# A change to a kernel

A Trainium2 kernel in raw Bass. Each change is traced through the code before it is run; then its result is given, and at the end why.

## The inputs

From the reference program:

~~~python
D_MODEL = 1024
BATCH = 1
SEQ = 512
DEPTH = 2
N_A = DEPTH // 2
N_B = DEPTH - N_A
N_HEADS = 16
HEAD_DIM = D_MODEL // N_HEADS
CONV_W = 31
FFN_DIM = 2816
FFN_CONV_W = 3
PLE_DIM = 256
Q_BLOCK = 128
LN_EPS = 1e-5
DN_ALPHA = (2.0 * DEPTH) ** 0.25
DN_BETA = (8.0 * DEPTH) ** -0.25
D_MIX = D_MODEL
GLA_HEADS = 4
GLA_DK = 64
GLA_DV = 128
GLA_WIDTH = GLA_HEADS * GLA_DV
GLA_KEY_WIDTH = GLA_HEADS * GLA_DK
GLA_GATE_RANK = 16
GLA_GATE_TEMP = 16.0
GLA_CHUNK = 64
MLA_HEADS = 4
MLA_NOPE = 128
MLA_ROPE = 64
MLA_QK = MLA_NOPE + MLA_ROPE
MLA_DV = 128
MLA_WIDTH = MLA_HEADS * MLA_DV
MLA_Q_RANK = 256
MLA_KV_RANK = 128
ROPE_THETA = 10000.0
EPS = 1e-6
IN_SPLITS = (GLA_KEY_WIDTH, GLA_KEY_WIDTH, GLA_WIDTH, GLA_GATE_RANK, GLA_WIDTH,
             MLA_Q_RANK, MLA_KV_RANK, MLA_ROPE, MLA_WIDTH)
D_IN = sum(IN_SPLITS)
_drawn_inputs = setup_inputs
def setup_inputs(seed=0):
    out = dict(first_inputs(seed))
    for name, value in second_inputs(seed + 1).items():
        if name != "x":
            out[name + "_2"] = value
    return out
def setup_inputs(seed=0):
    import zlib
    import numpy as np
    out = dict(_drawn_inputs(seed))
    spreads = {}
    factors = {'a_pw1_b': 4.223,
     'a_dw_b': 3.973,
     'a_ln_g': 7.214,
     'a_ln_b': 8.0,
     'ffn_conv_b': 6.864,
     'b_gla_gate_2': 8.0,
     'gla_norm_g_2': 4.676,
     'mla_q_norm_g_2': 8.0,
     'mla_kv_norm_g_2': 8.0,
     'q_head_g_2': 8.0,
     'k_head_g_2': 8.0}
    for name, (base, spread) in spreads.items():
        noise = np.random.default_rng([zlib.crc32(name.encode()), seed]).standard_normal(out[name].shape)
        drawn = base * np.exp(spread * noise) if base else spread * noise
        out[name] = __import__('jax').numpy.asarray(drawn.astype(out[name].dtype))
    for name, factor in factors.items():
        out[name] = (out[name] * factor).astype(out[name].dtype)
    return out
~~~

## The kernel

This version passes the check below. Parts that the changes do not touch are left out, as marked.

~~~python
from contextlib import ExitStack
import concourse.bass as bass
from concourse import mybir
ALU = mybir.AluOpType
ACT = mybir.ActivationFunctionType
AX = mybir.AxisListType
F32 = mybir.dt.float32
FR = mybir.dt.float32r
BF = mybir.dt.bfloat16
I32 = mybir.dt.int32
S = 512
D = 1024
KD = 8
FT = 22
NU = 8
RAW, SLOTS, AHEAD = 4, 4, 3
ALPHA = 4.0 ** 0.25
TAPS = 31
PE_TAPS = 12
NEG = -1e30
def grouped(mat, nk, cols, g):
    out = []
    for c0 in range(0, len(cols), g):
        out += [(mat, k, c) for k in range(nk) for c in cols[c0:c0 + g]]
    return out
def ffn_order(layer):
    out = []
    for f in range(FT):
        out += [(f"up{layer}", k, f) for k in range(KD)] + [(f"gate{layer}", k, f) for k in range(KD)]
    return out
def weight_order():
    o = []
    def align():
        while len(o) % 4:
            o.append(None)
    for f in range(8):
        o.extend([("pw1", k, f) for k in range(KD)] + [("pw1", k, 8 + f) for k in range(KD)])
    o += grouped("pw2", KD, list(range(8)), 4)
    for layer in range(2):
        if layer == 1:
            o += grouped("wq", KD, list(range(8)), 4)
            o += grouped("wk", KD, list(range(8)), 4)
            align()
            for half in range(2):
                o += [("wv", k, 4 * half + c) for k in range(KD) for c in range(4)]
            o += grouped("wo", KD, list(range(8)), 1)
        for f0 in range(0, 8, 2):
            o += grouped(f"pg{layer}", KD, [f0, f0 + 1], 2)
            o += grouped(f"pp{layer}", 2, [f0, f0 + 1], 2)
        o += ffn_order(layer)
        o += grouped(f"down{layer}", FT, list(range(8)), 1)
    for layer in range(2):
        align()
        o += grouped(f"in{layer}", KD, list(range(4)), 4)
        o += grouped(f"in{layer}", KD, list(range(4, 8)), 4)
        align()
        o += [(f"in{layer}", k, 8 + c) for k in range(KD) for c in range(4)]
        o += grouped(f"in{layer}", KD, list(range(12, 20)), 1)
        o += grouped(f"uq{layer}", 2, list(range(8)), 1)
        o += grouped(f"ukv{layer}", 1, list(range(4)), 1)
        align()
        o += [(f"ukv{layer}", 0, 4 + c) for c in range(4)]
        o += grouped(f"out{layer}", KD, list(range(8)), 1)
    while len(o) % NU:
        o.append(None)
    return o
def param_order():
    o = [("b1", 16), ("dww", 8 * TAPS), ("dwb", 8), ("lng", 8), ("lnb", 8), ("b2", 8)]
    for i in range(2):
        o += [(f"mixg{i}", 8), (f"mixb{i}", 8), (f"fcw{i}", 3 * FT), (f"fcb{i}", FT),
              (f"fg{i}", 8), (f"fb{i}", 8), (f"ng{i}", 8), (f"bgg{i}", 2), (f"glag{i}", 1),
              (f"mqg{i}", 2), (f"mkvg{i}", 1), (f"qgn{i}", 1), (f"qga{i}", 1), (f"qgb{i}", 1),
              (f"kgn{i}", 1), (f"kga{i}", 1), (f"kgb{i}", 1)]
    at, n = {}, 0
    for name, w in o:
        at[name] = n
        n += w
    return at, n
CONST = {"ident": (0, 128), "ones": (128, 128), "tri": (256, 128), "msb": (384, 128), "mml": (512, 128),
         "mgl": (640, 128), "scan": (768, 512), "invf": (1280, 1), "sgn": (1281, 1), "mhalf": (1282, 8),
         "one": (1290, 1), "epsr": (1291, 1)}
NCONST = 1292
class Queue:
    def __init__(self):
        self.items = {e: [] for e in ("pe", "act", "dve", "pool", "sp")}
        self.count = {}
    def put(self, eng, fn, *deps, inc=True, sem=None, by=1):
        sem = sem or eng
        tok = None
        if inc:
            self.count[sem] = self.count.get(sem, 0) + by
            tok = (sem, self.count[sem])
        self.items[eng].append((fn, flat(deps), sem if inc else None, by))
        return tok
    def last(self):
        return [(e, self.count[e]) for e in ("pe", "act", "dve", "pool") if e in self.count]
    def emit(self, eng, e, sems):
        seen = {}
        for fn, deps, sem, by in self.items[eng]:
            for s, v in deps:
                if seen.get(s, 0) < v:
                    e.wait_ge(sems[s], v)
                    seen[s] = v
            ins = fn(e)
            if sem is not None:
                ins.then_inc(sems[sem], by)
def flat(deps):
    out = []
    for d in deps:
        if d is None:
            continue
        if isinstance(d, tuple) and len(d) == 2 and isinstance(d[0], str):
            out.append(d)
        else:
            out += flat(d)
    need = {}
    for s, v in out:
        need[s] = max(need.get(s, 0), v)
    return list(need.items())
class Buf:
    def __init__(self, t, free=()):
        self.t = t
        self.free = list(free)
def build(nc, a, out):
    q = Queue()
    ctx = ExitStack()
    par, npar = param_order()
    order = weight_order()
    nunit = len(order) // NU
    def sb(stack, name, shape, dt=F32):
        return stack.enter_context(nc.sbuf_tensor(name, shape, dt))
    with ctx:
        bank = [Buf(ctx.enter_context(nc.psum_tensor(f"bank{i}", [128, 512], F32))) for i in range(8)]
        cst = sb(ctx, "cst", [128, NCONST])
        prm = sb(ctx, "prm", [128, npar])
        identb = sb(ctx, "identb", [128, 128], BF)
        msb = sb(ctx, "msb", [128, 128], BF)
        mml = sb(ctx, "mml", [128, 128], BF)
        trir = sb(ctx, "trir", [128, 128], FR)
        onesr = sb(ctx, "onesr", [128, 128], FR)
        X = sb(ctx, "X", [128, KD, S])
        XH = sb(ctx, "XH", [128, KD, S], FR)
        XL = sb(ctx, "XL", [128, KD, S], FR)
        wraw = [Buf(sb(ctx, f"wraw{i}", [128, NU * 128])) for i in range(RAW)]
        wh = [Buf(sb(ctx, f"wh{i}", [128, NU * 128], FR)) for i in range(SLOTS)]
        wl = [sb(ctx, f"wl{i}", [128, NU * 128], FR) for i in range(SLOTS)]
        st = sb(ctx, "st", [128, 48])
        def C(name, rows=slice(0, 128)):
            o, n = CONST[name]
            return cst[rows, o:o + n]
        def P(name, j=0, rows=slice(0, 128)):
            return prm[rows, par[name] + j:par[name] + j + 1]
        def act(o, i, f, *deps, bias=None, scale=None, accum=None):
            kw = {}
            if bias is not None:
                kw["bias"] = bias
            if scale is not None:
                kw["scale"] = scale
            if accum is not None:
                kw["accum_out"] = accum
            return q.put("act", lambda e: e.activation(o, i, f, **kw), *deps)
        def stt(o, i0, s, i1, op0, op1, *deps):
            return q.put("dve", lambda e: e.scalar_tensor_tensor(out=o, in0=i0, scalar=s, in1=i1,
                                                                  op0=op0, op1=op1), *deps)
        def tt(o, i0, i1, op, *deps, eng="dve"):
            return q.put(eng, lambda e: e.tensor_tensor(o, i0, i1, op), *deps)
        def ts(o, i0, s1, s2, op0, op1, *deps, eng="dve"):
            if op1 is None:
                return q.put(eng, lambda e: e.tensor_scalar(o, i0, s1, None, op0), *deps)
            return q.put(eng, lambda e: e.tensor_scalar(o, i0, s1, s2, op0, op1), *deps)
        def cp(o, i, *deps, eng="dve"):
            return q.put(eng, lambda e: e.tensor_copy(o, i), *deps)
        def mm(o, l, r, start, stop, *deps, inc=False):
            return q.put("pe", lambda e: e.matmul(o, l, r, start=start, stop=stop, skip_group_check=True),
                         *deps, inc=inc)
        def dma(sem, o, i, *deps, eng="sp"):
            return q.put(eng, lambda e: e.dma_start(o, i), *deps, sem=sem, by=16)
        def split(h, l, x, *deps, hi="act"):
            if hi == "act":
                t = act(h, x, ACT.Copy, *deps)
            else:
                t = cp(h, x, *deps)
            return tt(l, x, h.bitcast(F32), ALU.subtract, t, *deps)
        t_c = dma("d_c", cst[:, :], a["consts"])
        t_x = dma("d_x", X[:, :, :], a["xt"].rearrange("p (k n) -> p k n", k=KD))
        t_p = dma("d_p", prm[:, :], a["params"])
        ready = {}
        state = {"pos": 0, "made": 0, "read": 0}
        def read_unit(u):
            r = wraw[u % RAW]
            ready[("raw", u)] = dma(f"d_w{u % RAW}", r.t[:, :], a["wstream"][u], r.free)
        def make_unit(u):
            r, h, l = wraw[u % RAW], wh[u % SLOTS], wl[u % SLOTS]
            t1 = act(h.t[:, :], r.t[:, :], ACT.Copy, ready[("raw", u)], h.free)
            t2 = tt(l[:, :], r.t[:, :], h.t[:, :].bitcast(F32), ALU.subtract, t1, ready[("raw", u)], h.free)
            r.free = [t1, t2]
            ready[u] = t2
        def ensure(u):
            while state["made"] <= min(u + AHEAD, nunit - 1):
                n = state["made"]
                while state["read"] <= min(n + RAW - 1, nunit - 1):
                    read_unit(state["read"])
                    state["read"] += 1
                make_unit(n)
                state["made"] += 1
# ... lines 206 to 218 left out
        def skip():
            p = state["pos"]
            if p % NU == 0:
                ensure(p // NU)
            state["pos"] += 1
            if state["pos"] % NU == 0:
                wh[(p // NU) % SLOTS].free = [("pe", q.count["pe"])]
        def group(mat, nk, cols, banks, rhs, n=S):
            toks = []
            for k in range(nk):
                xh, xl, dep = rhs(k)
                for c, b in zip(cols, banks):
                    h, l, wd, ends, slot = take((mat, k, c))
                    o = b.t[:, 0:n]
                    last = k == nk - 1
                    mm(o, h, xh, k == 0, False, wd, dep, b.free if k == 0 else None)
                    mm(o, h, xl, False, False)
                    t = mm(o, l, xh, False, last, inc=last or ends)
                    if ends:
                        slot.free = [t]
                    if last:
                        toks.append(t)
            return toks
        nb = [0]
        def banks(n, pool=6):
            got = [bank[(nb[0] + i) % pool] for i in range(n)]
            nb[0] += n
            return got
        def linear(mat, nk, cols, g, rhs, evac, pool=6):
            for c0 in range(0, len(cols), g):
                cc = cols[c0:c0 + g]
                bb = banks(len(cc), pool)
                for c, b, t in zip(cc, bb, group(mat, nk, cc, bb, rhs)):
                    b.free = [evac(c, b.t, t)]
        def token_major(mat, nk, c0, bb, lhs):
            toks = []
            for k in range(nk):
                h, l, wd, ends, slot = take((mat, k, c0), 4)
                xh, xl, dep = lhs(k)
                for i, b in enumerate(bb):
                    ts_ = slice(i * 128, (i + 1) * 128)
                    last = k == nk - 1
                    mm(b.t[:, :], xh[:, ts_], h, k == 0, False, wd, dep, b.free if k == 0 else None)
                    mm(b.t[:, :], xl[:, ts_], h, False, False)
                    t = mm(b.t[:, :], xh[:, ts_], l, False, last, inc=last or (ends and i == 3))
                    if last:
                        toks.append(t)
                if ends:
                    slot.free = [t]
            return toks
        class Ring:
            def __init__(self, stack, name, n, shape, dt=F32, free=()):
                self.b = [Buf(sb(stack, f"{name}{i}", shape, dt), free) for i in range(n)]
                self.n = 0
            def get(self):
                self.n += 1
                return self.b[(self.n - 1) % len(self.b)]
        tmp = Ring(ctx, "tmp", 4, [128, S])
        sqr = Ring(ctx, "sqr", 2, [128, S])
        t_idb = act(identb[:, :], C("ident"), ACT.Copy, t_c)
        act(msb[:, :], C("msb"), ACT.Copy, t_c)
        act(mml[:, :], C("mml"), ACT.Copy, t_c)
        cp(trir[:, :], C("tri"), t_c)
        t_ones = cp(onesr[:, :], C("ones"), t_c)
        t_cb = [("act", q.count["act"]), t_ones]
        class Stats:
            def __init__(self, centred=True):
                self.c = centred
                self.b = bank[6]
                self.n = 0
            def add(self, x, dep):
                s = sqr.get()
                t2 = act(s.t[:, :], x, ACT.Square, dep, s.free)
                first = self.n == 0
                for j in range(4):
                    if self.c:
                        mm(self.b.t[:, j:j + 1], x[:, j * 128:(j + 1) * 128], C("ones")[:, 0:1],
                           first and j == 0, False, dep, t_c, self.b.free if first else None)
                for j in range(4):
                    self.t = mm(self.b.t[:, 4 + j:5 + j], s.t[:, j * 128:(j + 1) * 128], C("ones")[:, 0:1],
                                first and j == 0 and not self.c, False, t2, t_c,
                                self.b.free if first else None, inc=(j == 3))
                s.free = [self.t]
                self.n += 1
            def done(self, n, eps):
                m, v, r, nm = st[:, 0:4], st[:, 4:8], st[:, 8:12], st[:, 12:16]
                inv = 1.0 / n
                if self.c:
                    t = ts(m, self.b.t[:, 0:4], inv, None, ALU.mult, None, self.t)
                    t1 = stt(v, m, -1.0, m, ALU.mult, ALU.mult, t)
                    t1 = stt(v, self.b.t[:, 4:8], inv, v, ALU.mult, ALU.add, t1)
                    t1 = ts(v, v, 0.0, eps, ALU.max, ALU.add, t1)
                else:
                    t1 = ts(v, self.b.t[:, 4:8], inv, eps, ALU.mult, ALU.add, self.t)
                tr = q.put("pool", lambda e: e.tensor_tensor(r, v, C("mhalf")[:, 0:4], ALU.pow), t1, t_c)
                da = tmp.get()
                idb = C("ident").unsqueeze(1).broadcast_to([128, 4, 128])
                t2 = tt(da.t[:, :].rearrange("p (j n) -> p j n", j=4), idb,
                        r.unsqueeze(2).broadcast_to([128, 4, 128]), ALU.mult, tr, da.free)
                ta = mm(bank[6].t[:, :], C("ones"), da.t[:, :], True, True, t2, t1, inc=True)
                da.free = [ta]
                self.tb = None
                if self.c:
                    t3 = stt(nm, m, -1.0, r, ALU.mult, ALU.mult, tr)
                    db = tmp.get()
                    t4 = tt(db.t[:, :].rearrange("p (j n) -> p j n", j=4), idb,
                            nm.unsqueeze(2).broadcast_to([128, 4, 128]), ALU.mult, t3, db.free)
                    self.tb = mm(bank[7].t[:, :], C("ones"), db.t[:, :], True, True, t4, bank[7].free, inc=True)
                    db.free = [self.tb]
                self.ta = ta
                return ta
        def normalise(sx, src, dst, dh, dl, g, b, func=ACT.Identity, free=()):
            toks = []
            for f in range(KD):
                u = tmp.get()
                t = tt(u.t[:, :], src(f), bank[6].t[:, :], ALU.mult, sx.ta, u.free)
                t = tt(u.t[:, :], u.t[:, :], bank[7].t[:, :], ALU.add, t, sx.tb)
                tb = t
                t1 = act(dst(f), u.t[:, :], func, t, free, bias=P(b, f), scale=P(g, f))
                u.free = [t1]
                toks.append(split(dh(f), dl(f), dst(f), t1, free))
            bank[6].free = [tb]
            bank[7].free = [tb]
            return toks
        xa = lambda f: X[:, f, :]
        xh = lambda f: XH[:, f, :]
        xl = lambda f: XL[:, f, :]
        ph = ExitStack()
        Y = sb(ph, "Y", [128, KD, S])
        GH = sb(ph, "GH", [128, KD, S], FR)
        GL = sb(ph, "GL", [128, KD, S], FR)
        PAD = TAPS - 1
        cr = Ring(ph, "cin", 2, [128, PAD + S])
        chr_ = Ring(ph, "cinh", 2, [128, PAD + S], FR)
        clr = Ring(ph, "cinl", 2, [128, PAD + S], FR)
        accr = Ring(ph, "acc", 2, [128, S])
        dgh = Ring(ph, "dgh", 4, [128, 128], FR)
        dgl = Ring(ph, "dgl", 4, [128, 128], FR)
        for b in cr.b:
            b.free = [q.put("dve", lambda e, b=b: e.memset(b.t[:, 0:PAD], 0.0))]
        ensure(0)
        xt = [split(xh(k), xl(k), xa(k), t_x) for k in range(KD)]
        rx = lambda k: (xh(k), xl(k), xt[k])
        s1 = Stats()
        taps = []
        def pe_taps():
            for f, ci, ch, cl, tsp, b, dv in taps:
                for n in range(PE_TAPS):
                    k = TAPS - 1 - n
                    dh_, dl_ = dgh.get(), dgl.get()
                    t1 = act(dh_.t[:, :], C("ident"), ACT.Copy, dh_.free, t_c, t_p, scale=P("dww", f * TAPS + k))
                    t2 = stt(dl_.t[:, :], C("ident"), P("dww", f * TAPS + k), dh_.t[:, :].bitcast(F32), ALU.mult,
                             ALU.subtract, t1, dl_.free)
                    mm(b.t[:, :], dh_.t[:, :], ch.t[:, k:k + S], n == 0, False, t2, tsp, b.free)
                    mm(b.t[:, :], dh_.t[:, :], cl.t[:, k:k + S], False, False)
                    t = mm(b.t[:, :], dl_.t[:, :], ch.t[:, k:k + S], False, n == PE_TAPS - 1, inc=True)
                    dh_.free = [t]
                    dl_.free = [t]
                ch.free = [t]
                cl.free = [t]
                dv(t)
            taps.clear()
        for f in range(8):
            ba, bg = banks(2)
            ta, = group("pw1", KD, [f], [ba], rx)
            tg, = group("pw1", KD, [8 + f], [bg], rx)
            if taps:
                pe_taps()
            sg = tmp.get()
            t = act(sg.t[:, :], bg.t[:, :], ACT.Sigmoid, tg, sg.free, t_p, bias=P("b1", 8 + f))
            bg.free = [t]
            ci, ch, cl = cr.get(), chr_.get(), clr.get()
            tc_ = stt(ci.t[:, PAD:], ba.t[:, :], P("b1", f), sg.t[:, :], ALU.add, ALU.mult, t, ta, ci.free)
            ba.free = [tc_]
            sg.free = [tc_]
            tsp = split(ch.t[:, :], cl.t[:, :], ci.t[:, :], tc_, ch.free, cl.free)
            nv = TAPS - PE_TAPS
            accs = [accr.get(), accr.get()]
            last = [None, None]
            for k in range(nv):
                j = k % 2
                ac = accs[j]
                w = P("dww", f * TAPS + k)
                src = ci.t[:, k:k + S]
                if k == 0:
                    last[j] = ts(ac.t[:, :], src, w, P("dwb", f), ALU.mult, ALU.add, tc_, ac.free)
                elif k == 1:
                    last[j] = ts(ac.t[:, :], src, w, None, ALU.mult, None, tc_, ac.free)
                else:
                    last[j] = stt(ac.t[:, :], src, w, ac.t[:, :], ALU.mult, ALU.add, last[j])
            ci.free = [last[0], last[1], tsp]
            t = tt(Y[:, f, :], accs[0].t[:, :], accs[1].t[:, :], ALU.add, last)
            accs[0].free = [t]
            accs[1].free = [t]
            bt, = banks(1)
            def dv(tp, f=f, bt=bt, t=t):
                t = tt(Y[:, f, :], Y[:, f, :], bt.t[:, :], ALU.add, t, tp)
                bt.free = [t]
                s1.add(Y[:, f, :], t)
            taps.append((f, ci, ch, cl, tsp, bt, dv))
        pe_taps()
        s1.done(D, 1e-5)
        ty = normalise(s1, lambda f: Y[:, f, :], lambda f: Y[:, f, :], lambda f: GH[:, f, :],
                       lambda f: GL[:, f, :], "lng", "lnb", ACT.Silu)
        s2 = Stats()
        def evac_mix(c, b, t):
            u = tmp.get()
            t1 = act(u.t[:, :], b[:, :], ACT.Identity, t, u.free, bias=P("b2", c))
            t2 = stt(xa(c), xa(c), ALPHA, u.t[:, :], ALU.mult, ALU.add, t1)
            u.free = [t2]
            s2.add(xa(c), t2)
            return t1
        linear("pw2", KD, list(range(8)), 4, lambda k: (GH[:, k, :], GL[:, k, :], ty[k]), evac_mix)
        s2.done(D, 1e-5)
        xt = normalise(s2, xa, xa, xh, xl, "mixg0", "mixb0")
        rx = lambda k: (xh(k), xl(k), xt[k])
        ph.close()
        def ffn(layer, xt, over):
            ph = ExitStack()
            HH = sb(ph, f"HH{layer}", [128, FT, S], FR)
            HL = sb(ph, f"HL{layer}", [128, FT, S], FR)
            pth = HH[:, FT - 2:FT, :]
            ptl = HL[:, FT - 2:FT, :]
            tp = []
            for k in range(2):
                pt = tmp.get()
                t = dma(f"d_p{layer}{k}", pt.t[:, :], a["pt"][layer][:, k * S:(k + 1) * S], pt.free)
                tp.append(split(pth[:, k, :], ptl[:, k, :], pt.t[:, :], t, over))
                pt.free = [tp[-1]]
            rx = lambda k: (xh(k), xl(k), xt[k])
            for f0 in range(0, 8, 2):
                cols = [f0, f0 + 1]
                b1, b2 = banks(2), banks(2)
                t1 = group(f"pg{layer}", KD, cols, b1, rx)
                t2 = group(f"pp{layer}", 2, cols, b2, lambda k: (pth[:, k, :], ptl[:, k, :], tp))
                for i, c in enumerate(cols):
                    u, w = tmp.get(), tmp.get()
                    t = act(u.t[:, :], b1[i].t[:, :], ACT.Sigmoid, t1[i], u.free)
                    b1[i].free = [t]
                    t = tt(w.t[:, :], u.t[:, :], b2[i].t[:, :], ALU.mult, t, t2[i], w.free)
                    b2[i].free = [t]
                    u.free = [t]
                    t = stt(xa(c), xa(c), ALPHA, w.t[:, :], ALU.mult, ALU.add, t, xt)
                    w.free = [t]
            tpe = t2[1]
            th = []
            fcw, fcb = f"fcw{layer}", f"fcb{layer}"
            for f in range(FT):
                bu, bg = banks(2)
                tu, = group(f"up{layer}", KD, [f], [bu], rx)
                tg, = group(f"gate{layer}", KD, [f], [bg], rx)
                u = tmp.get()
                w = lambda j: P(fcw, 3 * f + j)
                t = act(u.t[:, :], bg.t[:, :], ACT.Identity, tg, u.free, scale=w(2), bias=P(fcb, f))
                t = stt(u.t[:, 1:S], bg.t[:, 0:S - 1], w(1), u.t[:, 1:S], ALU.mult, ALU.add, t)
                t = stt(u.t[:, 2:S], bg.t[:, 0:S - 2], w(0), u.t[:, 2:S], ALU.mult, ALU.add, t)
                bg.free = [t]
                t = act(u.t[:, :], u.t[:, :], ACT.Silu, t)
                v = tmp.get()
                t = tt(v.t[:, :], u.t[:, :], bu.t[:, :], ALU.mult, t, tu, v.free)
                u.free = [t]
                bu.free = [t]
                t = split(HH[:, f, :], HL[:, f, :], v.t[:, :], t, over, tpe)
                v.free = [t]
                th.append(t)
            s = Stats()
            def evac(c, b, t):
                t = tt(xa(c), xa(c), b[:, :], ALU.add, t)
                s.add(xa(c), t)
                return t
            linear(f"down{layer}", FT, list(range(8)), 1, lambda k: (HH[:, k, :], HL[:, k, :], th[k]), evac)
# ... lines 490 to 493 left out
        s3, over = ffn(0, xt, q.last())
        xt = normalise(s3, xa, xa, xh, xl, "fg0", "fb0")
        ph = ExitStack()
        Q = sb(ph, "Q", [128, KD, S])
        K = sb(ph, "K", [128, KD, S])
        pair = {n: Ring(ph, n, 2, [128, S], FR, over) for n in ("qh", "ql", "kh", "kl")}
        V = sb(ph, "V", [128, 4, D])
        rx = lambda k: (xh(k), xl(k), xt[k])
        tq, tk = {}, {}
        def evac_qk(dst, scale, toks):
            def evac(c, b, t):
                toks[c] = act(dst[:, c, :], b[:, :], ACT.Copy, t, over, scale=scale)
                return toks[c]
            return evac
# ... lines 508 to 518 left out
        OFF = [0, 512, 1024, 1280]
        ZB = [(0, 0), (1, 0), (2, 0), (1, 384)]
        SO = [0, 512, 896, 1152]
# ... lines 522 to 529 left out
        def make_pair(hp):
            qh, ql, kh, kl = (pair[n].get() for n in ("qh", "ql", "kh", "kl"))
            t1 = split(qh.t[:, :], ql.t[:, :], Q[:, hp, :], tq[hp], qh.free)
            t2 = split(kh.t[:, :], kl.t[:, :], K[:, hp, :], tk[hp], kh.free)
            split_pair[hp] = (qh, ql, kh, kl, [t1, t2])
        def zap(bs, kb):
            j, o = ZB[kb]
            return bs[j].t[:, o:o + W4[kb]]
        def sb_scores(h):
            hp, r = h // 2, slice(64 * (h % 2), 64 * (h % 2) + 64)
            bs = [bank[3 * (h % 2) + i] for i in range(3)]
            if h % 2 == 0:
                make_pair(hp)
            qh, ql, kh, kl, tsp = split_pair[hp]
            toks = [None] * 4
            for kb in range(4):
                z = zap(bs, kb)
                ks, qs = slice(kb * 128, kb * 128 + 128), slice(kb * 128, S)
                fr = bs[ZB[kb][0]].free
                mm(z, kh.t[r, ks], qh.t[r, qs], kb != 3, False, tsp, fr)
                mm(z, kh.t[r, ks], ql.t[r, qs], False, False)
                mm(z, kl.t[r, ks], qh.t[r, qs], False, False)
                toks[kb] = mm(z[:, 0:128], identb[:, :], msb[:, :], False, False, t_cb, inc=True)
            qh.free = kh.free = [toks[3]]
            return bs, toks
        def sb_soft(h, bs, zt):
            m, sh, sl = mr.get(), shr.get(), slr.get()
            tm = []
            for kb in range(4):
                tm.append(act(m.t[:, SO[kb]:SO[kb] + W4[kb]], zap(bs, kb), ACT.Abs, zt[3], m.free))
            t = act(m.t[:, :], m.t[:, :], ACT.Exp, tm, scale=-1.0)
            t = act(m.t[:, :], m.t[:, :], ACT.Ln, t, t_c, bias=1.0)
            tz = []
            for kb in range(4):
                c = slice(SO[kb], SO[kb] + W4[kb])
                tz.append(stt(m.t[:, c], zap(bs, kb), 0.0, m.t[:, c], ALU.max, ALU.add, t))
            t1 = cp(sh.t[:, :], m.t[:, :], tz, sh.free)
            t2 = tt(sl.t[:, :], m.t[:, :], sh.t[:, :].bitcast(F32), ALU.subtract, t1, sl.free)
            m.free = [t1, t2]
            return sh, sl, tz, t2
        def sb_sum(bs, so):
            sh, sl, tz, td = so
            toks = []
            for kb in range(4):
                for k2 in range(kb, 4):
                    z = zap(bs, kb)[:, 128 * (k2 - kb):]
                    c = slice(SO[k2], SO[k2] + W4[k2])
                    l = trir if k2 == kb else onesr
                    mm(z, l[:, :], sh.t[:, c], False, False, td, tz, t_cb)
                    t = mm(z, l[:, :], sl.t[:, c], False, k2 == 3, inc=k2 == 3)
                toks.append(t)
            sh.free = [t]
            sl.free = [t]
            return toks
        def sb_out(h, bs, zt):
            am = ar.get()
            te = []
            for kb in range(4):
                te.append(act(am.t[:, SO[kb]:SO[kb] + W4[kb]], zap(bs, kb), ACT.Exp, zt[3], am.free))
            for b in bs:
                b.free = [te[-1]]
            hp, r = h // 2, slice(64 * (h % 2), 64 * (h % 2) + 64)
            ob = bank[6 + hp % 2]
            for kb in range(4):
                t = mm(ob.t[r, kb * 128:S], V[:, kb, h * 64:h * 64 + 64], am.t[:, SO[kb]:SO[kb] + W4[kb]],
                       kb == 0, kb == 3, te[kb], tv, ob.free if h % 2 == 0 else None, inc=kb == 3)
            am.free = [t]
            if h % 2:
                u = tmp.get()
                t = act(u.t[:, :], ob.t[:, :], ACT.Copy, t, u.free)
                ob.free = [t]
                t = split(xh(hp), xl(hp), u.t[:, :], t, tpx, hi="dve")
                u.free = [t]
                return t
        to = []
        onr = sb(ph, "onneg", [128, 128], FR)
        t_on = ts(onr[:, :], C("ones"), -1.0, None, ALU.mult, None, over)
        onesr_pos, onesr = onesr, onr
        t_cb = t_cb + [t_on]
        nxt = sb_scores(0)
        for h in range(16):
            cur = nxt
            so = sb_soft(h, *cur)
            if h < 15:
                nxt = sb_scores(h + 1)
            zt = sb_sum(cur[0], so)
            t = sb_out(h, cur[0], zt)
            if h % 2:
                to.append(t)
        s4 = Stats()
        def evac_wo(c, b, t):
            t = stt(xa(c), xa(c), ALPHA, b[:, :], ALU.mult, ALU.add, t)
            s4.add(xa(c), t)
            return t
        linear("wo", KD, list(range(8)), 1, lambda k: (xh(k), xl(k), to[k]), evac_wo)
        s4.done(D, 1e-5)
        over = q.last()
        ph.close()
        xt = normalise(s4, xa, xa, xh, xl, "mixg1", "mixb1", free=over)
        s5, over = ffn(1, xt, over)
        xt = normalise(s5, xa, xa, xh, xl, "fg1", "fb1")
        ph = ExitStack()
        cosT = sb(ph, "cosT", [128, S])
        sinT = sb(ph, "sinT", [128, S])
        ang, rr, kk = tmp.get(), tmp.get(), tmp.get()
        posi = rr.t[:, :].bitcast(I32)
        t = dma("d_pos", posi, a["pos"].partition_broadcast(128), rr.free)
        t = cp(ang.t[:, :], posi, t, ang.free)
        rr.free = [t]
        t = ts(ang.t[:, :], ang.t[:, :], C("invf"), None, ALU.mult, None, t)
        MAGIC = 12582912.0
        TP1, TP2, TP3 = 6.28125, 0.0019340515136718750, 1.2556659146679e-06
        for dst, quarter, shift in ((sinT, 0.0, 0.0), (cosT, 0.25, 1.5707963267948966)):
            t1 = ts(kk.t[:, :], ang.t[:, :], 0.15915494309189535, quarter, ALU.mult, ALU.add, t, kk.free)
            t1 = ts(kk.t[:, :], kk.t[:, :], MAGIC, None, ALU.add, None, t1)
            t1 = ts(kk.t[:, :], kk.t[:, :], -MAGIC, None, ALU.add, None, t1)
# ... lines 646 to 655 left out
        ang.free = [t_rope]
# ... lines 657 to 664 left out
        PT = sb(ph, "PT", [128, 4, S])
# ... lines 666 to 693 left out
        for layer in range(2):
            L = str(layer)
# ... lines 696 to 715 left out
            def to_sbuf(dst):
                def evac(c, b, t):
                    t = act(dst(c), b[:, :], ACT.Copy, t, fl)
                    got[c] = t
                    return t
                return evac
            def evac0(c, b, t):
                if c == 0:
                    act(kpa[0:64, :], b[0:64, :], ACT.Copy, t, fl)
                    t1 = act(kpa[64:128, :], b[0:64, :], ACT.Copy, t, fl)
                    t2 = cp(lr[64:80, :], b[64:80, :], t, t1, lrb.free)
                    for r0, r1 in ((0, 32), (32, 0), (64, 32), (96, 0)):
                        t2 = cp(kpb[r0:r0 + 32, :], b[r1:r1 + 32, :], t, t1, fl)
                    got[c] = [t1, t2]
                    return t2
                dst = ckv[:, :] if c == 1 else cq[:, c - 2, :]
                return to_sbuf(lambda c: dst)(c, b, t)
# ... lines 733 to 801 left out
            def evac_gate(c, b, t):
                t = act(gates[:, c - 12, :], b[:, :], ACT.Silu, t, fl)
                got[c] = t
                return t
# ... lines 806 to 852 left out
            def evac_q(c, b, t):
                dst = qraw[c] if c < 4 else (lab[:, c - 4, :] if c < 6 else rb[:, c - 6, :])
                t = act(dst, b[:, :], ACT.Copy, t, tla)
                got[("q", c)] = t
                return t
# ... lines 858 to 860 left out
            def evac_k(c, b, t):
                t = act(kraw[c], b[:, :], ACT.Copy, t, tla)
                got[("k", c)] = t
                return t
# ... lines 865 to 872 left out
            def rope(dst, xa_, xb_, ga, gb, deps, free):
                u, v = tmp.get(), tmp.get()
                t1 = stt(u.t[:, :], xa_, ga, cosT[:, :], ALU.mult, ALU.mult, deps, u.free, t_rope)
                t2 = stt(v.t[:, :], xb_, gb, sinT[:, :], ALU.mult, ALU.mult, deps, v.free)
                t3 = tt(dst, u.t[:, :], v.t[:, :], ALU.add, t1, t2, free)
                u.free = [t3]
                v.free = [t3]
                return t3
# ... lines 881 to 883 left out
            SC = 192 ** -0.5
# ... lines 885 to 934 left out
            def evac_out(c, b, t):
                t = tt(xa(c), xa(c), b[:, :], ALU.add, t)
                xn[c] = t
                if layer == 1:
                    dma("d_o", a["o"][:, c * S:(c + 1) * S], xa(c), t)
                return t
# ... lines 941 to 944 left out
        sems = {n: ctx.enter_context(nc.semaphore("s_" + n)) for n in names}
        block = ctx.enter_context(nc.Block())
        @block.sync
        def _(e):
            q.emit("sp", e, sems)
            e.wait_ge(sems["d_o"], q.count["d_o"])
        @block.tensor
        def _(e):
            q.emit("pe", e, sems)
        @block.scalar
        def _(e):
            q.emit("act", e, sems)
        @block.vector
        def _(e):
            q.emit("dve", e, sems)
        @block.gpsimd
        def _(e):
            q.emit("pool", e, sems)
# ... lines 963 to 991 left out
    def put(name, v):
        v = v.reshape(-1, 128).T
        pr[:, at[name]:at[name] + v.shape[1]] = v
# ... lines 995 to 1017 left out
    def turn(v, k):
        return np.ascontiguousarray(v.T.reshape(k, 128, S).transpose(1, 0, 2).reshape(128, k * S))
# ... lines 1020 to 1025 left out
    def put(name, v):
        o, n = CONST[name]
        c[:, o:o + n] = v
# ... lines 1029 to 1043 left out
def kernel(**inputs):
# ... lines 1045 to 1052 left out
    for name in sorted(arrays):
        v = arrays[name]
        aps[name] = nc.dram_tensor(f"in_{name}", v.shape, _mybir.dt.from_np(v.dtype), kind="ExternalInput").ap()
    aps["o"] = nc.dram_tensor("out_0", (128, KD * S), _mybir.dt.float32, kind="ExternalOutput").ap()
# ... lines 1057 to 1061 left out
~~~

## The check

Each version is built for the chip and then run in the instruction-level simulator with its race detector on. The run must end, and the outputs must be finite and agree with the reference within bounds. A version can fail by a data race, a semaphore race, a deadlock, NaN or inf, wrong values, a read of memory that it has not written, or a refusal by the build. The simulator fills memory that was never written with NaN and refuses most reads of bytes that still belong to an earlier tile.

## Change 1, to the kernel above

~~~diff
--- before.py
+++ after.py
@@ -13,11 +13,13 @@
 KD = 8
 FT = 22
 NU = 8
-RAW, SLOTS, AHEAD = 4, 4, 3
+RAW, SLOTS, AHEAD = 3, 4, 3
 ALPHA = 4.0 ** 0.25
 TAPS = 31
-PE_TAPS = 12
+PE_TAPS = 9
+POOL_TAPS = 8
 NEG = -1e30
+LNEXP = 6
 def grouped(mat, nk, cols, g):
     out = []
     for c0 in range(0, len(cols), g):
@@ -44,9 +46,9 @@
             for half in range(2):
                 o += [("wv", k, 4 * half + c) for k in range(KD) for c in range(4)]
             o += grouped("wo", KD, list(range(8)), 1)
-        for f0 in range(0, 8, 2):
-            o += grouped(f"pg{layer}", KD, [f0, f0 + 1], 2)
-            o += grouped(f"pp{layer}", 2, [f0, f0 + 1], 2)
+        for f0 in range(0, 8, 4):
+            o += grouped(f"pg{layer}", KD, list(range(f0, f0 + 4)), 4)
+            o += grouped(f"pp{layer}", 2, list(range(f0, f0 + 4)), 1)
         o += ffn_order(layer)
         o += grouped(f"down{layer}", FT, list(range(8)), 1)
     for layer in range(2):
@@ -136,8 +138,8 @@
         identb = sb(ctx, "identb", [128, 128], BF)
         msb = sb(ctx, "msb", [128, 128], BF)
         mml = sb(ctx, "mml", [128, 128], BF)
-        trir = sb(ctx, "trir", [128, 128], FR)
-        onesr = sb(ctx, "onesr", [128, 128], FR)
+        acc_s = Buf(sb(ctx, "acc_s", [128, S]))
+        acc_q = Buf(sb(ctx, "acc_q", [128, S]))
         X = sb(ctx, "X", [128, KD, S])
         XH = sb(ctx, "XH", [128, KD, S], FR)
         XL = sb(ctx, "XL", [128, KD, S], FR)
@@ -170,6 +172,9 @@
             return q.put(eng, lambda e: e.tensor_scalar(o, i0, s1, s2, op0, op1), *deps)
         def cp(o, i, *deps, eng="dve"):
             return q.put(eng, lambda e: e.tensor_copy(o, i), *deps)
+        def table(n):
+            q.put("act", lambda e: e.add_instruction(mybir.InstLoadActFuncSet(
+                name=nc.get_next_instruction_name(), engine=mybir.EngineType.Activation, act_func_set_id=n)), inc=False)
         def mm(o, l, r, start, stop, *deps, inc=False):
             return q.put("pe", lambda e: e.matmul(o, l, r, start=start, stop=stop, skip_group_check=True),
                          *deps, inc=inc)
@@ -278,31 +283,36 @@
         t_idb = act(identb[:, :], C("ident"), ACT.Copy, t_c)
         act(msb[:, :], C("msb"), ACT.Copy, t_c)
         act(mml[:, :], C("mml"), ACT.Copy, t_c)
-        cp(trir[:, :], C("tri"), t_c)
-        t_ones = cp(onesr[:, :], C("ones"), t_c)
-        t_cb = [("act", q.count["act"]), t_ones]
+        t_cb = [("act", q.count["act"])]
         class Stats:
-            def __init__(self, centred=True):
-                self.c = centred
+            def __init__(self, centred=True, eng="dve"):
+                self.c, self.eng, self.n = centred, eng, 0
                 self.b = bank[6]
-                self.n = 0
             def add(self, x, dep):
-                s = sqr.get()
-                t2 = act(s.t[:, :], x, ACT.Square, dep, s.free)
-                first = self.n == 0
-                for j in range(4):
+                if self.n == 0:
+                    self.x0, self.d0 = x, dep
+                    self.tq = act(acc_q.t[:, :], x, ACT.Square, dep, acc_q.free)
+                else:
+                    s = sqr.get()
+                    t = act(s.t[:, :], x, ACT.Square, dep, s.free)
                     if self.c:
-                        mm(self.b.t[:, j:j + 1], x[:, j * 128:(j + 1) * 128], C("ones")[:, 0:1],
-                           first and j == 0, False, dep, t_c, self.b.free if first else None)
-                for j in range(4):
-                    self.t = mm(self.b.t[:, 4 + j:5 + j], s.t[:, j * 128:(j + 1) * 128], C("ones")[:, 0:1],
-                                first and j == 0 and not self.c, False, t2, t_c,
-                                self.b.free if first else None, inc=(j == 3))
-                s.free = [self.t]
+                        a0 = self.x0 if self.n == 1 else acc_s.t[:, :]
+                        self.ts = tt(acc_s.t[:, :], a0, x, ALU.add, self.d0, dep,
+                                     acc_s.free if self.n == 1 else self.ts, eng=self.eng)
+                    self.tq = tt(acc_q.t[:, :], acc_q.t[:, :], s.t[:, :], ALU.add, t, self.tq, eng=self.eng)
+                    s.free = [self.tq]
                 self.n += 1
+            def rows(self):
+                for i, (a, t) in enumerate([(acc_s, self.ts), (acc_q, self.tq)] if self.c else [(acc_q, self.tq)]):
+                    for j in range(4):
+                        o = self.b.t[:, 4 * (i + (not self.c)) + j:][:, 0:1]
+                        self.t = mm(o, a.t[:, j * 128:(j + 1) * 128], C("ones")[:, 0:1], i == 0 and j == 0, False, t, t_c,
+                                    self.b.free if i == 0 and j == 0 else None, inc=j == 3)
+                    a.free = [self.t]
             def done(self, n, eps):
                 m, v, r, nm = st[:, 0:4], st[:, 4:8], st[:, 8:12], st[:, 12:16]
                 inv = 1.0 / n
+                self.rows()
                 if self.c:
                     t = ts(m, self.b.t[:, 0:4], inv, None, ALU.mult, None, self.t)
                     t1 = stt(v, m, -1.0, m, ALU.mult, ALU.mult, t)
@@ -345,31 +355,41 @@
         xl = lambda f: XL[:, f, :]
         ph = ExitStack()
         Y = sb(ph, "Y", [128, KD, S])
-        GH = sb(ph, "GH", [128, KD, S], FR)
-        GL = sb(ph, "GL", [128, KD, S], FR)
         PAD = TAPS - 1
         cr = Ring(ph, "cin", 2, [128, PAD + S])
         chr_ = Ring(ph, "cinh", 2, [128, PAD + S], FR)
         clr = Ring(ph, "cinl", 2, [128, PAD + S], FR)
-        accr = Ring(ph, "acc", 2, [128, S])
-        dgh = Ring(ph, "dgh", 4, [128, 128], FR)
-        dgl = Ring(ph, "dgl", 4, [128, 128], FR)
+        accr = Ring(ph, "acc", 4, [128, S])
+        prr = Ring(ph, "prod", 2, [128, S])
+        acp = Ring(ph, "accp", 1, [128, S])
+        dgh = Ring(ph, "dgh", 2 * PE_TAPS, [128, 128], FR)
+        dgl = Ring(ph, "dgl", 2 * PE_TAPS, [128, 128], FR)
+        dwh = sb(ph, "dwh", [128, 8 * TAPS], FR)
+        dwl = sb(ph, "dwl", [128, 8 * TAPS])
+        dww = prm[:, par["dww"]:par["dww"] + 8 * TAPS]
+        t = cp(dwh[:, :], dww, t_p)
+        t_dw = tt(dwl[:, :], dww, dwh[:, :].bitcast(F32), ALU.subtract, t)
         for b in cr.b:
             b.free = [q.put("dve", lambda e, b=b: e.memset(b.t[:, 0:PAD], 0.0))]
         ensure(0)
         xt = [split(xh(k), xl(k), xa(k), t_x) for k in range(KD)]
         rx = lambda k: (xh(k), xl(k), xt[k])
-        s1 = Stats()
+        s1 = Stats(eng="pool")
         taps = []
+        def make_diags(f):
+            got = []
+            for n in range(PE_TAPS):
+                c = f * TAPS + TAPS - 1 - n
+                dh_, dl_ = dgh.get(), dgl.get()
+                t1 = act(dh_.t[:, :], C("ident"), ACT.Copy, dh_.free, t_c, t_dw, scale=dwh[:, c:c + 1].bitcast(F32))
+                t2 = act(dl_.t[:, :], C("ident"), ACT.Copy, dl_.free, scale=dwl[:, c:c + 1])
+                got.append((dh_, dl_, t2))
+            return got
         def pe_taps():
-            for f, ci, ch, cl, tsp, b, dv in taps:
-                for n in range(PE_TAPS):
+            for f, ch, cl, tsp, b, diags, dv in taps:
+                for n, (dh_, dl_, td) in enumerate(diags):
                     k = TAPS - 1 - n
-                    dh_, dl_ = dgh.get(), dgl.get()
-                    t1 = act(dh_.t[:, :], C("ident"), ACT.Copy, dh_.free, t_c, t_p, scale=P("dww", f * TAPS + k))
-                    t2 = stt(dl_.t[:, :], C("ident"), P("dww", f * TAPS + k), dh_.t[:, :].bitcast(F32), ALU.mult,
-                             ALU.subtract, t1, dl_.free)
-                    mm(b.t[:, :], dh_.t[:, :], ch.t[:, k:k + S], n == 0, False, t2, tsp, b.free)
+                    mm(b.t[:, :], dh_.t[:, :], ch.t[:, k:k + S], n == 0, False, td, tsp, b.free)
                     mm(b.t[:, :], dh_.t[:, :], cl.t[:, k:k + S], False, False)
                     t = mm(b.t[:, :], dl_.t[:, :], ch.t[:, k:k + S], False, n == PE_TAPS - 1, inc=True)
                     dh_.free = [t]
@@ -378,6 +398,7 @@
                 cl.free = [t]
                 dv(t)
             taps.clear()
+        diags = make_diags(0)
         for f in range(8):
             ba, bg = banks(2)
             ta, = group("pw1", KD, [f], [ba], rx)
@@ -392,7 +413,18 @@
             ba.free = [tc_]
             sg.free = [tc_]
             tsp = split(ch.t[:, :], cl.t[:, :], ci.t[:, :], tc_, ch.free, cl.free)
-            nv = TAPS - PE_TAPS
+            nv = TAPS - PE_TAPS - POOL_TAPS
+            ap_ = acp.get()
+            tpl = ap_.free
+            for k in range(nv, nv + POOL_TAPS):
+                w, src = P("dww", f * TAPS + k), ci.t[:, k:k + S]
+                if k == nv:
+                    tpl = act(ap_.t[:, :], src, ACT.Copy, tc_, tpl, scale=w)
+                else:
+                    pb = prr.get()
+                    t1 = act(pb.t[:, :], src, ACT.Copy, pb.free, scale=w)
+                    tpl = tt(ap_.t[:, :], ap_.t[:, :], pb.t[:, :], ALU.add, t1, tpl, eng="pool")
+                    pb.free = [tpl]
             accs = [accr.get(), accr.get()]
             last = [None, None]
             for k in range(nv):
@@ -406,20 +438,24 @@
                     last[j] = ts(ac.t[:, :], src, w, None, ALU.mult, None, tc_, ac.free)
                 else:
                     last[j] = stt(ac.t[:, :], src, w, ac.t[:, :], ALU.mult, ALU.add, last[j])
-            ci.free = [last[0], last[1], tsp]
-            t = tt(Y[:, f, :], accs[0].t[:, :], accs[1].t[:, :], ALU.add, last)
-            accs[0].free = [t]
+            ci.free = [last[0], last[1], tsp, t1]
+            t = tt(accs[0].t[:, :], accs[0].t[:, :], accs[1].t[:, :], ALU.add, last)
             accs[1].free = [t]
-            bt, = banks(1)
-            def dv(tp, f=f, bt=bt, t=t):
-                t = tt(Y[:, f, :], Y[:, f, :], bt.t[:, :], ALU.add, t, tp)
+            bt = bank[6 + f % 2]
+            def dv(tp, f=f, bt=bt, t=t, ac=accs[0], ap_=ap_, tpl=tpl):
+                t = tt(ac.t[:, :], ac.t[:, :], ap_.t[:, :], ALU.add, t, tpl)
+                ap_.free = [t]
+                t = tt(Y[:, f, :], ac.t[:, :], bt.t[:, :], ALU.add, t, tp)
+                ac.free = [t]
                 bt.free = [t]
                 s1.add(Y[:, f, :], t)
-            taps.append((f, ci, ch, cl, tsp, bt, dv))
+            taps.append((f, ch, cl, tsp, bt, diags, dv))
+            if f < 7:
+                diags = make_diags(f + 1)
         pe_taps()
         s1.done(D, 1e-5)
-        ty = normalise(s1, lambda f: Y[:, f, :], lambda f: Y[:, f, :], lambda f: GH[:, f, :],
-                       lambda f: GL[:, f, :], "lng", "lnb", ACT.Silu)
+        ty = normalise(s1, lambda f: Y[:, f, :], lambda f: Y[:, f, :], xh, xl, "lng", "lnb", ACT.Silu,
+                       free=("pe", q.count["pe"]))
         s2 = Stats()
         def evac_mix(c, b, t):
             u = tmp.get()
@@ -428,7 +464,7 @@
             u.free = [t2]
             s2.add(xa(c), t2)
             return t1
-        linear("pw2", KD, list(range(8)), 4, lambda k: (GH[:, k, :], GL[:, k, :], ty[k]), evac_mix)
+        linear("pw2", KD, list(range(8)), 4, lambda k: (xh(k), xl(k), ty[k]), evac_mix)
         s2.done(D, 1e-5)
         xt = normalise(s2, xa, xa, xh, xl, "mixg0", "mixb0")
         rx = lambda k: (xh(k), xl(k), xt[k])
@@ -446,21 +482,25 @@
                 tp.append(split(pth[:, k, :], ptl[:, k, :], pt.t[:, :], t, over))
                 pt.free = [tp[-1]]
             rx = lambda k: (xh(k), xl(k), xt[k])
-            for f0 in range(0, 8, 2):
-                cols = [f0, f0 + 1]
-                b1, b2 = banks(2), banks(2)
+            for f0 in range(0, 8, 4):
+                cols = list(range(f0, f0 + 4))
+                b1 = banks(4)
                 t1 = group(f"pg{layer}", KD, cols, b1, rx)
-                t2 = group(f"pp{layer}", 2, cols, b2, lambda k: (pth[:, k, :], ptl[:, k, :], tp))
+                sg = []
                 for i, c in enumerate(cols):
-                    u, w = tmp.get(), tmp.get()
+                    u = tmp.get()
                     t = act(u.t[:, :], b1[i].t[:, :], ACT.Sigmoid, t1[i], u.free)
                     b1[i].free = [t]
-                    t = tt(w.t[:, :], u.t[:, :], b2[i].t[:, :], ALU.mult, t, t2[i], w.free)
-                    b2[i].free = [t]
+                    sg.append((u, t))
+                for i, c in enumerate(cols):
+                    b2, = banks(1)
+                    t2, = group(f"pp{layer}", 2, [c], [b2], lambda k: (pth[:, k, :], ptl[:, k, :], tp))
+                    u, t = sg[i]
+                    t = tt(u.t[:, :], u.t[:, :], b2.t[:, :], ALU.mult, t, t2)
+                    b2.free = [t]
+                    t = stt(xa(c), xa(c), ALPHA, u.t[:, :], ALU.mult, ALU.add, t, xt)
                     u.free = [t]
-                    t = stt(xa(c), xa(c), ALPHA, w.t[:, :], ALU.mult, ALU.add, t, xt)
-                    w.free = [t]
-            tpe = t2[1]
+            tpe = t2
             th = []
             fcw, fcb = f"fcw{layer}", f"fcb{layer}"
             for f in range(FT):
@@ -575,19 +615,21 @@
                     z = zap(bs, kb)[:, 128 * (k2 - kb):]
                     c = slice(SO[k2], SO[k2] + W4[k2])
                     l = trir if k2 == kb else onesr
-                    mm(z, l[:, :], sh.t[:, c], False, False, td, tz, t_cb)
+                    mm(z, l[:, :], sh.t[:, c], False, False, td, tz, t_sb)
                     t = mm(z, l[:, :], sl.t[:, c], False, k2 == 3, inc=k2 == 3)
                 toks.append(t)
             sh.free = [t]
             sl.free = [t]
             return toks
-        def sb_out(h, bs, zt):
+        def sb_exp(h, bs, zt):
             am = ar.get()
             te = []
             for kb in range(4):
                 te.append(act(am.t[:, SO[kb]:SO[kb] + W4[kb]], zap(bs, kb), ACT.Exp, zt[3], am.free))
             for b in bs:
                 b.free = [te[-1]]
+            return am, te
+        def sb_out(h, am, te):
             hp, r = h // 2, slice(64 * (h % 2), 64 * (h % 2) + 64)
             ob = bank[6 + hp % 2]
             for kb in range(4):
@@ -601,21 +643,28 @@
                 t = split(xh(hp), xl(hp), u.t[:, :], t, tpx, hi="dve")
                 u.free = [t]
                 return t
+        trir = sb(ph, "trir", [128, 128], FR)
+        onesr = sb(ph, "onesr", [128, 128], FR)
+        t_on = cp(trir[:, :], C("tri"), over)
+        t_on = ts(onesr[:, :], C("ones"), -1.0, None, ALU.mult, None, over)
+        t_sb = t_cb + [t_on]
         to = []
-        onr = sb(ph, "onneg", [128, 128], FR)
-        t_on = ts(onr[:, :], C("ones"), -1.0, None, ALU.mult, None, over)
-        onesr_pos, onesr = onesr, onr
-        t_cb = t_cb + [t_on]
-        nxt = sb_scores(0)
+        table(LNEXP)
+        cur = sb_scores(0)
+        so = sb_soft(0, *cur)
+        prev = None
         for h in range(16):
-            cur = nxt
-            so = sb_soft(h, *cur)
             if h < 15:
                 nxt = sb_scores(h + 1)
+            if prev:
+                to.append(sb_out(h - 1, *prev))
             zt = sb_sum(cur[0], so)
-            t = sb_out(h, cur[0], zt)
-            if h % 2:
-                to.append(t)
+            if h < 15:
+                so = sb_soft(h + 1, *nxt)
+            prev = sb_exp(h, cur[0], zt)
+            cur = nxt
+        to.append(sb_out(15, *prev))
+        to = to[1::2]
         s4 = Stats()
         def evac_wo(c, b, t):
             t = stt(xa(c), xa(c), ALPHA, b[:, :], ALU.mult, ALU.add, t)
~~~

### Trace

1. Hunks in order.
 - Constants: `RAW` 4→3, `PE_TAPS` 12→9, `POOL_TAPS = 8`, `LNEXP = 6`.
 - `weight_order`: `pg` in column groups of 4, `pp` one column at a time.
 - Global `trir`, `onesr` removed; `acc_s`, `acc_q` added.
 - `table` emits an activation-table load with no increment.
 - `Stats`: sums gathered in SBUF, PE used for them only in `rows`.
 - Conv: `GH`, `GL` gone; `acc` ring 4, `prod` 2, `accp` 1, diagonal rings 18; `dwh`, `dwl`; `make_diags`; Pool taps; `bt` is bank 6 or 7.
 - `normalise` for s1 and `pw2` use `xh`, `xl`.
 - `ffn` head: four `tmp` buffers held, then one bank per column.
 - Attention: `sb_exp` split off `sb_out`, local `trir`, `onesr`, new loop order.

2. Can a cycle arise? Each `put` takes tokens already returned by earlier `put` calls, and each engine stream keeps call order. Waits therefore point backward in one total order. No reordering in this diff can close a cycle. What remains is stale `.free` lists, which would show as races.

3. `RAW` = 3. At n=0 units 0, 1, 2 are read. At n=1 unit 3 goes to slot 0, whose `r.free = [t1, t2]` came from `make_unit(0)`. At general n, unit n+2 takes the slot of n−1, already made. Each slot keeps its own `d_w` semaphore, and the next DMA waits for consumers that waited for the previous one. The list `names` is left out.

4. `Stats.add`, s1, on Pool. n=0: Square into `acc_q` after `acc_q.free`; `x0` kept. n=1: `acc_s = x0 + x` with both deps and `acc_s.free`. n=2..7: waits on `self.ts` and `self.tq`. The Trainium skill's GPSIMD Engine Reference says consecutive Pool instructions are no barrier between cores; each accumulation waits on its predecessor's token anyway. All operands are SBUF, so Pool may take them. `sqr` slots are released by `self.tq`, after the only reader.

5. `rows`. Centred: i=0 writes columns 0–3, i=1 columns 4–7. Uncentred: `i + (not self.c)` gives 4–7, which `done` reads. Is one start enough? The first matmul (i=0, j=0) starts and clears bits over bank 6 in all quadrants; the other columns then overwrite, which is the PSUM page's rule for `first_mm`. Each column is written once. `self.t` ends as the last incremented token, and `a.free` holds a token at or after the last read of each accumulator. An uncentred one-add case needs only `tq`, and `self.ts` is not evaluated there.

6. Bank 6 and 7 shared by conv and statistics. f=0 uses 6, f=1 uses 7, f=2 uses 6 again. `pe_taps` for f runs in iteration f+1, and `dv` sets `bt.free` there, so f=2's matmul (recorded in iteration 3) sees f=0's release. At the end bank 6 was freed by `dv(6)` and bank 7 by `dv(7)`; `rows` waits `self.b.free`, the `tb` matmul waits `bank[7].free`. The broadcast matmul into bank 6 waits `t1`, after the row sums were read. Conv no longer asks `banks` for `bt`, so the six-bank rotation never collides with it.

7. Tap coverage: nv = 31−9−8 = 14. DVE takes 0–13, ACT and Pool 14–21, PE k = 30 down to 22. Nothing overlaps or is missed; the bias enters once at k=0.

8. Pool taps, f=0: k=14 writes `ap_` on ACT after `tc_`; k=15..21 use `prod` slots alternately, each freed by the Pool add. The later ACT reads of `ci` name no dep, but they stand behind k=14 on ACT, whose queue is strict FIFO. `accp` has one slot: does f=1 wait for f=0's reader? In iteration 1 `pe_taps()` runs `dv(0)`, setting `ap_.free = [t]`, before `acp.get()`. `ci.free` ends with `t1` of k=21, covering ACT's earlier reads by count.

9. Held accumulators: f uses `acc` slots 0,1; f+1 uses 2,3; f+2 returns to 0,1. Slot 0 was released by `dv(f)` in iteration f+1; slot 1 right after the merge. Good through f=7.

10. Diagonals: `make_diags(0)` fills 0–8, `make_diags(1)` fills 9–17, `make_diags(2)` (end of iteration 1) reuses 0–8, whose `.free` came from `pe_taps` for f=0 earlier in iteration 1. `dwh` and `dwl` are written by DVE under `t_dw`; the first ACT use waits it, and the `dl_` copy follows on the same queue. `td` is the later token, so it covers `dh_`. `dwh` is already rounded, so identity times it is exact; `dwl` carries the remainder.

11. `XH`, `XL` reused for the gated result. pw1 reads them until the last group; `free=("pe", q.count["pe"])` is taken after `s1.done`, past all those matmuls, and reaches both `act` and `split`. The s2 normalise overwrites them again with no `free`. It stands behind `sx.ta`, which depends through the sums on evacuations of every pw2 group. Ordered.

12. `ffn` head. `grouped(pg, 8, 4 cols, 4)` matches `group` with four columns; `pp` order (k0,c),(k1,c) matches the single-column call. Counts are unchanged, so alignment stands. Banks: p..p+3 for gates, then p+4, p+5, p, p+1; the last two were freed by the sigmoids. Four `tmp` slots are held at once, exactly the ring, and no other `get` intervenes before each `u.free = [t]`. `tpe = t2` is the last `pp` token, guarding `HH[:, FT-2:]`.

13. Attention. h=0: scores(1) on banks 3–5, sum(0) on 0–2, soft(1), exp(0). h=1: scores(2) on 0–2 wait `b.free` set by exp(0); then out(0). Does `am` get reused early? out(h) sets `am.free` in iteration h+1 before `sb_exp(h+1)` asks for a slot. `sh` and `sl` are freed by sum(h) before soft(h+1). These hold even for rings of one; ring sizes are left out. Pair buffers take `qh.free` from each scores call.

14. Output side: out(14) is called at h=15, out(15) after. `to` has 16 entries, `to[1::2]` the eight odd ones. `ob.free` is waited at even h and set at odd h−1.

15. `trir`, `onesr`: allocated and written under `over`, both on DVE; `t_on`, the later, gates through `t_sb`. The minus sign is kept. They die with `ph.close()`, and no printed line reads either name afterwards; left-out lines are not judged.

16. `table(6)`: no semaphore, so `ins.then_inc` is skipped. The activations behind it are Copy, Abs, Exp and Ln. The Trainium skill's ScalarE page names a set holding both exp and ln, and says the back end loads a set before any activation that lacks one. It does not say which id that set has; this stays an open risk.

17. Space: global −4 KiB (`wraw`) −1 KiB +4 KiB. Conv loses 32 KiB and gains roughly 26. Attention gains 0.5 KiB against the global loss. No phase grows.

18. Weighing: no race, stale release or wrong index was found. The riskiest new access is pw2's operand split overwriting `XH` while pw1 might read it; `free=("pe", q.count["pe"])` closes it. The explicit table load and unseen users of `trir` are the residual doubts. The forecast is a pass.

Verdict before the run: it passes the check (chance of passing: 83 in 100).

### Result

The version passed the check.

## Why change 1 passed

A near version failed with a data race:

~~~text
RaceCondition: Single-core race (core 0)
WRITE(dgh0) without proper synchronization with prior op READ(dgh0) which is PE instruction #98, but this WRITE is only synchronized with PE instructions through #48.
Prior Instruction I-996 :  PE Matmult out=[dt.float32@bank6_set:[[512, 128], [1, 512]]] in=[dt.float32r@cinl0_set+30:[[542, 128], [1, 512]], dt.float32r@dgh0_set:[[128, 128], [1, 128]]] start_tensor_calc=False stop_tensor_calc=False tile_size=(128, 128) tile_position=(0, 0) 
[cut]
~~~

From that version to this one:

~~~diff
--- before.py
+++ after.py
@@ -356,6 +356,4 @@
         ph = ExitStack()
         Y = sb(ph, "Y", [128, KD, S])
-        GH = sb(ph, "GH", [128, KD, S], FR)
-        GL = sb(ph, "GL", [128, KD, S], FR)
         PAD = TAPS - 1
         cr = Ring(ph, "cin", 2, [128, PAD + S])
@@ -365,6 +363,6 @@
         prr = Ring(ph, "prod", 2, [128, S])
         acp = Ring(ph, "accp", 1, [128, S])
-        dgh = Ring(ph, "dgh", 12, [128, 128], FR)
-        dgl = Ring(ph, "dgl", 12, [128, 128], FR)
+        dgh = Ring(ph, "dgh", 2 * PE_TAPS, [128, 128], FR)
+        dgl = Ring(ph, "dgl", 2 * PE_TAPS, [128, 128], FR)
         dwh = sb(ph, "dwh", [128, 8 * TAPS], FR)
         dwl = sb(ph, "dwl", [128, 8 * TAPS])
@@ -457,6 +455,6 @@
         pe_taps()
         s1.done(D, 1e-5)
-        ty = normalise(s1, lambda f: Y[:, f, :], lambda f: Y[:, f, :], lambda f: GH[:, f, :],
-                       lambda f: GL[:, f, :], "lng", "lnb", ACT.Silu)
+        ty = normalise(s1, lambda f: Y[:, f, :], lambda f: Y[:, f, :], xh, xl, "lng", "lnb", ACT.Silu,
+                       free=("pe", q.count["pe"]))
         s2 = Stats()
         def evac_mix(c, b, t):
@@ -467,5 +465,5 @@
             s2.add(xa(c), t2)
             return t1
-        linear("pw2", KD, list(range(8)), 4, lambda k: (GH[:, k, :], GL[:, k, :], ty[k]), evac_mix)
+        linear("pw2", KD, list(range(8)), 4, lambda k: (xh(k), xl(k), ty[k]), evac_mix)
         s2.done(D, 1e-5)
         xt = normalise(s2, xa, xa, xh, xl, "mixg0", "mixb0")
~~~

The tightest place is the diagonal ring. `make_diags(f + 1)` now runs at the end of iteration f, before `pe_taps` for f is recorded, so two sets of 9 are live at once. What keeps it right is `Ring(ph, "dgh", 2 * PE_TAPS, ...)` and its `dgl` twin: 18 slots. Set 0 takes 0–8, set 1 takes 9–17, set 2 returns to 0–8, whose `.free` was set when `pe_taps()` handled f=0 in iteration 1.

The near version had 12 slots. `make_diags(0)` took 0–8; `make_diags(1)` took 9, 10, 11, then 0–5 again, while `dgh0` through `dgh5` still had the empty `.free` list, since f=0's taps were not yet recorded. The ACT write therefore carried no wait on the PE read. The message fits: `WRITE(dgh0)` against a PE read of `dgh0` with moving operand `cinl0_set+30`, into `bank6`: tap k=30 of f=0, synchronized "only ... through #48".

The rule comes from the code: `.free` protects a slot only if its reader was recorded before the next `get`. The pair is named by the message; that the write is the one in `make_diags(1)` is likely. The other differing lines move the gated result from `GH`, `GL` to `XH`, `XL`; the message does not concern them.

On a chip. No chip run of this version is shown, and a pass in the simulator leaves that open.

The trace in hindsight. The forecast was right. Step 10 decided it: sets 0–8, 9–17, then 0–8 after f=0's release.

Step 14 misplaces one release. With `ob = bank[6 + hp % 2]` the pairs alternate between two banks, so the `ob.free` waited at even h was set at h−3, not at h−1; the ordering holds all the same.

Step 17's figures hold: "Conv loses 32 KiB and gains roughly 26". Per partition, `acc` adds 4 KiB, `prod` 4, `accp` 2, the diagonals 14 × 2 × 512 B = 14 KiB (each ring goes from 4 slots to 18), `dwh` and `dwl` 1,984 B: about 26 KiB. The phase shrinks.

Step 17 also says "No phase grows"; attention gains 0.5 KiB there, because the global change is −4 −1 +4 = −1 KiB, so its net is −0.5 KiB and the words hold.

The pass settles for the simulator the doubts on `table(LNEXP)` and on unseen users of `trir`. Steps 3, 13, 15 rest partly on left-out lines.

To carry over. When buffers for the next trip are made before the current trip's readers are recorded, check that the ring holds both sets, since an unset `.free` gives no wait.
